# A change to a kernel

A Trainium2 kernel in raw Bass. Each change is traced through the code before it is run; then its result is given, and at the end why.

## The inputs

From the reference program:

~~~python
D_MODEL = 1024
BATCH = 1
SEQ = 256
DEPTH = 2
PLE_DIM = 256
NSA_HEADS = 8
NSA_HEAD_DIM = 64
NSA_GROUPS = 2
NSA_Q_PER_GROUP = NSA_HEADS // NSA_GROUPS
CMP_BLOCK = 32
CMP_STRIDE = 16
CMP_HIDDEN = 4 * NSA_HEAD_DIM
SLC_BLOCK = 64
N_SELECT = 16
WINDOW = 512
Q_BLOCK = 128
RET_HEADS = 4
RET_HEAD_DIM = 128
RET_CHUNK = 128
ROPE_BASE = 10000.0
D_FF = 4 * D_MODEL
EPS = 1e-6
MASK_VALUE = -1e30
FORCE_SCORE = 1e4
NSA_Q_W = NSA_HEADS * NSA_HEAD_DIM
NSA_KV_W = NSA_GROUPS * NSA_HEAD_DIM
NSA_GATE_W = 3 * NSA_HEADS
RET_W = RET_HEADS * RET_HEAD_DIM
IN_SPLITS = (NSA_Q_W, NSA_KV_W, NSA_KV_W, NSA_KV_W, NSA_KV_W, NSA_KV_W, NSA_KV_W, NSA_GATE_W,
             RET_W, RET_W, RET_W, RET_W, D_MODEL, D_MODEL)
D_IN = sum(IN_SPLITS)
HEAD_DIM = 64
MIX_WIDTH = D_MODEL
SB_WIDTH = MIX_WIDTH // 2
SB_HEADS = SB_WIDTH // HEAD_DIM
SSM_WIDTH = MIX_WIDTH - SB_WIDTH
SSM_GROUP = 16
SSM_GROUPS = SSM_WIDTH // SSM_GROUP
SSM_STATE = 64
DSA_HEADS = MIX_WIDTH // HEAD_DIM
def setup_inputs(seed=0):
    out = dict(first_inputs(seed))
    for name, value in second_inputs(seed + 1).items():
        if name != "x":
            out[name + "_2"] = value
    return out
def setup_inputs(seed=0):
    import zlib
    import numpy as np
    out = dict(_drawn_inputs(seed))
    spreads = {}
    factors = {'nsa_q_norm': 3.943,
     'nsa_k_norm': 3.636,
     'cmp_pos_k': 6.391,
     'cmp_pos_v': 2.844,
     'norm_ple': 3.099,
     'ssm_log_dt_2': 45.424,
     'ssm_lam_re_2': 64.0,
     'ssm_lam_im_2': 41.56,
     'ssm_b_re_2': 58.056,
     'ssm_b_im_2': 51.784,
     'ssm_c_re_2': 50.904,
     'ssm_c_im_2': 56.312,
     'ssm_b_glu_2': 53.031}
    for name, (base, spread) in spreads.items():
        noise = np.random.default_rng([zlib.crc32(name.encode()), seed]).standard_normal(out[name].shape)
        drawn = base * np.exp(spread * noise) if base else spread * noise
        out[name] = __import__('jax').numpy.asarray(drawn.astype(out[name].dtype))
    for name, factor in factors.items():
        out[name] = (out[name] * factor).astype(out[name].dtype)
    return out
~~~

## The kernel

This version passes the check below. Parts that the changes do not touch are left out, as marked.

~~~python
from contextlib import ExitStack
import numpy as np
import concourse.bass as bass
from concourse import mybir
F32 = mybir.dt.float32
F32R = mybir.dt.float32r
ALU = mybir.AluOpType
ACT = mybir.ActivationFunctionType
AX_X = mybir.AxisListType.X
P = 128
S = 256
TT = S // P
# ... lines 13 to 17 left out
BANK = 512
# ... lines 19 to 22 left out
HEADS, DH, GROUPS = 8, 64, 2
NCMP, CMP_STRIDE, CMP_LEN, CMP_HID = 16, 16, 32, 256
Z_Q, Z_KC, Z_VC, Z_KS, Z_VS, Z_KW, Z_VW, Z_GATE = 0, 512, 640, 768, 896, 1024, 1152, 1280
# ... lines 26 to 35 left out
IDX_HEADS, IDX_DIM, TOPK = 8, 32, min(256, S // 4)
# ... lines 37 to 52 left out
def constants():
# ... lines 54 to 56 left out
        lo, hi = CONST_AT[name]
# ... lines 58 to 75 left out
    put("cos", np.cos(ang.astype(np.float64)))
    put("sin", np.sin(ang.astype(np.float64)))
    put("own_rows", i[:, None] // 32 == np.arange(4)[None])
    put("suffix", i[:, None] >= i[None, :])
    put("ones", np.ones((P, P)))
    put("strict_keep", i[:, None] < i[None, :])
    put("strict_add", np.where(i[:, None] < i[None, :], 0.0, MASKED))
    put("rel", np.arange(S)[None, :] - P - i[:, None])
    put("fold", i[:, None] % 32 == np.arange(32)[None])
    return c
WIDE = [f"c{c}t{t}" for c in range(5) for t in range(TT)]
WIDE += [f"c{c}t{t}" for c in (5, 6, 7) for t in range(TT)] + ["c8t0", "o0", "c8t1"]
WIDE += [f"c9t{t}" for t in range(TT)] + ["o1", "yr0", "yr1"]
WIDE += [f"c10t{t}" for t in range(TT)] + [f"f{n}" for n in range(FB // 2)] + [f"g{n}" for n in range(4)]
# ... lines 90 to 96 stand in the diff
    order = [f"{pre}ff1.0"]
    for n in range(1, 8):
        order += [f"{pre}ff1.{n}", f"{pre}ff2.{n - 1}"]
# ... lines 100 to 104 left out
def _mlp_names(pre, n, kind):
    return [f"{pre}{kind}{i}" for i in range(n)]
# ... lines 107 to 137 left out
    def __init__(self, sem, per_layer, start=0):
        self.sem, self.per_layer, self.start = sem, per_layer, start
# ... lines 140 to 148 left out
        self.where, self.count, self.last = where, {}, None
    def up(self, signal, by=1):
        self.count[signal] = self.count.get(signal, 0) + by
        self.last = signal
        return signal.sem
    def at(self, signal, n):
        return self.where.value(signal, n)
# ... lines 156 to 160 left out
class Line:
    def __init__(self, banks, names, ready, saved):
        self.banks, self.names, self.ready, self.saved, self.at = banks, names, ready, saved, 0
    def next(self, name):
        assert self.names[self.at] == name, (self.names[self.at], name)
        self.at += 1
        return self.banks[(self.at - 1) % 2], self.at
    def nth_save(self, name):
        return self.names.index(name) + 3
# ... lines 170 to 174 left out
        self.mm, self.tp, self.next_tile, self.tile_done = mm, tp, next_tile, tile_done
# ... lines 176 to 187 left out
def program(nc, ctx, I, out):
# ... lines 189 to 208 left out
    psum = ctx.enter_context(nc.psum_tensor("psum", [P, 8 * BANK], F32))
    bank = [psum[:, b * BANK:(b + 1) * BANK] for b in range(8)]
    scores = psum[:, 4 * BANK:8 * BANK]
# ... lines 212 to 234 left out
    def part(lo, width, pattern=None, **sizes):
        ap = work[:, lo:lo + width]
        return ap.rearrange(pattern, **sizes) if pattern else ap
    qT = part(0, 1024, "p (b t) -> p b t", t=S)
    yaT = qT
# ... lines 240 to 250 left out
    for kind, j0, nj, place in W1_PARTS:
# ... lines 252 to 256 left out
    vz = part(7776, 256, "p (h d) -> p h d", d=DH)
    kcT = part(10784, 64, "p (g n) -> p g n", g=GROUPS)
    qn = part(6240, 1024, "p (t n) -> p t n", t=TT)
    pc = part(6240, 512, "p (t h n) -> p t h n", t=2, n=32)
    pcT = part(6752, 512, "p (b t) -> p b t", t=P)
# ... lines 262 to 267 left out
    ptb = [v.rearrange("p (b t) -> p b t", t=P) for v in (part(4096, 2048), tmp[:, 0:2048], part(4096, 2048))]
# ... lines 269 to 272 left out
    mx, sums, wts = tiny[:, 120:136], tiny[:, 136:152], tiny[:, 152:168]
# ... lines 274 to 316 left out
    BATCHES = [(0, 0, 4), (1, 0, 2), (1, 2, 2)]
    def batch_heads(b):
        _, h0, nh = BATCHES[b]
        return [4 * g + h for g in range(GROUPS) for h in range(h0, h0 + nh)]
    def batch_view(b):
        keys = (BATCHES[b][0] + 1) * P
# ... lines 323 to 329 left out
    def pe_kit(pe, st, wide_, aux_, tiles, splits, places):
        tile = {"at": 0, "owed": 0}
        def mm(o, lhsT, rhs, start, stop, signal=None):
            ins = pe.matmul(o, lhsT, rhs, start=start, stop=stop)
            if signal:
                ins.then_inc(st.up(signal), 1)
            elif tile["owed"]:
                ins.then_inc(st.up(tile_used, tile["owed"]), tile["owed"])
                tile["owed"] = 0
        def tp(o, in_, n=P, signal=None):
            ins = pe.transpose(o, in_, ident[0:n, 0:n])
            if signal:
                ins.then_inc(st.up(signal), 1)
            elif tile["owed"]:
                ins.then_inc(st.up(tile_used, tile["owed"]), tile["owed"])
                tile["owed"] = 0
        def next_tile(name, k, m):
            n = tile["at"]
            assert tiles[n] == name
            pe.wait_ge(tile_in[n % RING].sem, st.at(tile_in[n % RING], 16 * (n // RING + 1)))
            tile["at"] += 1
# ... lines 351 to 353 left out
        def turn_rows(names, source, ready=None, counts=(0, 0)):
# ... lines 355 to 398 left out
        def units_by_tile(line, names, w, col=0):
# ... lines 400 to 413 left out
            lo = w_lo[(tile["at"] - 1) % RING][:, 0:k * m].rearrange("p (k n) -> p k n", k=k)
# ... lines 415 to 438 left out
        def mlp(pre, turns, between=None, second_token=None, between_at=3):
# ... lines 440 to 455 left out
            def turn_hidden():
                for t in range(TT):
                    pe.wait_ge(wide_.saved.sem, st.at(wide_.saved, wide_.nth_save(f"{pre}f{t}")))
# ... lines 459 to 499 left out
            def ff2(n):
# ... lines 501 to 503 left out
                for q in range(4):
                    t, c = divmod(q, 2)
                    for k in range(4):
# ... lines 507 to 509 left out
                        tok, col = slice(t * P, (t + 1) * P), slice(c * BANK, (c + 1) * BANK)
# ... lines 511 to 524 left out
            assert tile["at"] == len(tiles) and not tile["owed"]
        return Kit(mm, tp, next_tile, tile_done, turn_rows, rows_by_tile, units_by_tile, rows_by_split, mlp, finish,
                   turn_token, project, next_split, wait_split, products)
    def pe_layer(pe, st):
        wide_, aux_ = wide.again(WIDE), aux.again(AUX)
        kit = pe_kit(pe, st, wide_, aux_, TILES, SPLITS, PLACES)
        mm, tp, next_tile, tile_done = kit.mm, kit.tp, kit.next_tile, kit.tile_done
        turn_rows, rows_by_tile = kit.turn_rows, kit.rows_by_tile
        def chunk(c, between=None, pieces={}):
            kit.rows_by_split(wide_, [f"c{c}t{t}" for t in range(TT)], f"in{c}", ht_split, (2, 4),
                              min(BANK, D_IN - c * BANK), between, pieces)
        def score_batch(b):
            t, h0, nh = BATCHES[b]
            view, keys = batch_view(b)
            if b:
                pe.wait_ge(exp_ready.sem, st.at(exp_ready, b))
            for n in range(nh):
                for kind in range(2):
                    for g in range(GROUPS):
                        last = n == nh - 1 and kind == g == 1
                        mm(view[:, (g * nh + n) * 2 + kind, :], qT[64 * g:64 * g + 64, h0 + n, t * P:(t + 1) * P],
                           kT[64 * g:64 * g + 64, kind, 0:keys], True, True, scores_ready if last else None)
        def turn_probs(b, n):
            if n == 0:
                pe.wait_ge(probs_ready.sem, st.at(probs_ready, b + 1))
            bk, nth = aux_.next(f"pt{b}.{n}")
            pe.wait_ge(aux_.saved.sem, st.at(aux_.saved, nth))
            for k in range(4):
# ... lines 553 to 572 stand in the diff
            for n, col in enumerate(pair):
                for t in range(TT):
                    tp(b[:, n * S + t * P:n * S + (t + 1) * P], z[:, t, col:col + P],
                       signal=aux_.ready if n == t == 1 else None)
        pe.wait_ge(small_in.sem, st.at(small_in, 16 * 9))
        b, nth = aux_.next("cols")
# ... lines 579 to 582 left out
        for c in range(3):
            chunk(c)
        pe.wait_ge(wide_.saved.sem, st.at(wide_.saved, wide_.nth_save("c1t1")))
        turn_pair("zc", (Z_KC, Z_VC))
        chunk(3)
        pe.wait_ge(aux_.saved.sem, st.at(aux_.saved, aux_.nth_save("zc")))
        pe.wait_ge(w1_in.sem, st.at(w1_in, 16 * len(W1_PARTS)))
        for kind in range(2):
# ... lines 591 to 603 left out
        pe.wait_ge(aux_.saved.sem, st.at(aux_.saved, aux_.nth_save("part1")))
        b, nth = aux_.next("hid")
        pe.wait_ge(aux_.saved.sem, st.at(aux_.saved, nth))
        for n in range(4):
            kind, half = divmod(n, 2)
# ... lines 609 to 611 left out
        pe.wait_ge(aux_.saved.sem, st.at(aux_.saved, aux_.nth_save("k")))
        score_batch(0)
        def compress():
            pe.wait_ge(aux_.saved.sem, st.at(aux_.saved, aux_.nth_save("hid")))
# ... lines 616 to 618 left out
            for kind in range(2):
                for half in range(2):
                    mm(b[:, kind * DH:(kind + 1) * DH], hidT[:, kind, half, :], w2[:, kind, half, :],
                       half == 0, half == 1, aux_.ready if kind == half == 1 else None)
        chunk(5, compress)
        def turn_compressed_key():
            pe.wait_ge(kc_ready.sem, st.at(kc_ready, 1))
            pe.wait_ge(aux_.saved.sem, st.at(aux_.saved, aux_.nth_save("w2")))
            b, nth = aux_.next("kcT")
            pe.wait_ge(aux_.saved.sem, st.at(aux_.saved, nth))
            tp(b[:, 0:P], kcd.rearrange("p u d -> p (u d)"), signal=aux_.ready)
        def compressed_scores(t):
# ... lines 631 to 640 stand in the diff
            pe.wait_ge(aux_.saved.sem, st.at(aux_.saved, nth))
            for n in range(4):
                tp(b[:, n * P:(n + 1) * P], pc[:, n // 2, 4 * (n % 2):4 * (n % 2) + 4, :].rearrange("p h n -> p (h n)"),
# ... lines 644 to 648 left out
        def turn_rotated(n):
            if n == 0:
                pe.wait_ge(rope_ready.sem, st.at(rope_ready, 1))
            a, t = divmod(n, 2)
            b, nth = aux_.next(f"rot{n}")
            pe.wait_ge(aux_.saved.sem, st.at(aux_.saved, nth))
            for h in range(RH):
                lo = (Z_RQ, Z_RK)[a] + h * RD
                tp(b[:, h * P:(h + 1) * P], z[:, t, lo:lo + RD], signal=aux_.ready if h == 3 else None)
        def retention_scores():
            pe.wait_ge(aux_.saved.sem, st.at(aux_.saved, aux_.nth_save("rot3")))
            pe.wait_ge(exp_ready.sem, st.at(exp_ready, 3))
            for h in range(RH):
                o = scores[:, h * BANK:h * BANK + 384]
                mm(o[:, 0:S], qkT[:, 1, h, 0:P], qkT[:, 0, h, :], True, True)
                mm(o[:, S:384], qkT[:, 1, h, P:S], qkT[:, 0, h, P:S], True, True, scores_ready if h == RH - 1 else None)
        def turn_p():
            b, nth = aux_.next("pT")
            pe.wait_ge(aux_.saved.sem, st.at(aux_.saved, nth))
            for k in range(2):
# ... lines 669 to 682 stand in the diff
        chunk(7, None, {(0, 1): lambda: compressed_scores(0), (0, 4): lambda: compressed_scores(1)})
        score_batch(2)
        chunk(8, first_token_values, {(0, 1): turn_compressed_probs, (0, 4): lambda: turn_probs(1, 0),
# ... lines 686 to 690 left out
        chunk(9, retention_scores, pieces)
        o, nth = wide_.next("o1")
# ... lines 693 to 696 left out
        for t in range(TT):
            o, nth = wide_.next(f"yr{t}")
            pe.wait_ge(wide_.saved.sem, st.at(wide_.saved, nth))
            for h in range(RH):
                v = [z[:, m, Z_RV + h * RD:Z_RV + (h + 1) * RD] for m in range(TT)]
                terms = [(inner[:, h, 0:P], v[0])] if t == 0 else [(inner[:, h, P:S], v[0]), (inner[:, h, S:384], v[1])]
                for n, (a, vv) in enumerate(terms):
# ... lines 704 to 711 stand in the diff
                pe.wait_ge(up_saved.sem, st.at(up_saved, first + n - 3))
            for k in range(4):
                if between and k == 2:
                    between()
                mm(scores[:, n * BANK:(n + 1) * BANK], xT[:, k, t * P:(t + 1) * P], w[:, k, c * BANK:(c + 1) * BANK],
                   k == 0, k == 3, up_ready if k == 3 else None)
        def turn_mixed(n):
            t, c = divmod(n, 2)
# ... lines 720 to 722 left out
            for k in range(4):
                lo = (4 * c + k) * P
                tp(b[:, k * P:(k + 1) * P], rows_t[:, t, lo:lo + P], signal=aux_.ready if k == 3 else None)
# ... lines 726 to 737 left out
        pe.wait_ge(aux_.saved.sem, st.at(aux_.saved, aux_.nth_save("yr1")))
# ... lines 739 to 769 left out
    def act_rsqrt(st, act, dst, src, scale, eps, signal=None, power=-0.5):
# ... lines 771 to 777 left out
    def act_norm(st, act, signal=None, power=-0.5, squares=gate_t):
# ... lines 779 to 782 left out
    def act_split(st, act, tiles, splits, name, halves=(0, 1)):
# ... lines 784 to 786 left out
        for h in halves:
            place = places[name][h]
# ... lines 789 to 802 left out
        n, nth = tiles.index(name), splits.index(name)
        signal, _ = lower_digits(name, splits)
# ... lines 805 to 809 left out
    def hidden_pairs(name):
        kind, _, num = name.rpartition(".")
        return (2 * int(num), 2 * int(num) + 1) if kind.endswith("ff1") else ()
    def act_relu(st, act, src, at, tok, signal):
        hi, h = (v[:, at, tok] for v in (hid_hi, hid_f))
        act.activation(h, src, ACT.Relu).then_inc(st.up(signal), 1)
# ... lines 816 to 819 left out
    def act_mlp_by_token(st, act, wide_, pre, tiles, splits):
        def save_rows(t):
            b, nth = wide_.next(f"{pre}f{t}")
            act.wait_ge(wide_.ready.sem, st.at(wide_.ready, nth))
            act.activation(hid_rows[t], b, ACT.Copy).then_inc(st.up(wide_.saved), 1)
# ... lines 825 to 832 left out
    def act_mlp(st, act, wide_, pre, tiles, splits, done=0):
        order = _mlp_tiles(pre)
        for here, ahead in list(zip(order, order[1:]))[done:]:
            if here != f"{pre}ff1.1" or not done:
                act_split(st, act, tiles, splits, ahead)
            for f in hidden_pairs(here):
# ... lines 839 to 842 left out
                act.activation(h, b, ACT.Relu).then_inc(st.up(wide_.saved), 1)
# ... lines 844 to 846 left out
                act.activation(hi, h, ACT.Copy).then_inc(st.up(hid_hi_ready), 1)
# ... lines 848 to 855 left out
    def dve_mlp(st, dve, pre, tiles, splits, done=0):
# ... lines 857 to 865 left out
    def act_layer(act, st):
        wide_, aux_ = wide.again(WIDE), aux.again(AUX)
        def save_half(c, t):
# ... lines 869 to 871 left out
            act.activation(z[:, t, c * BANK:c * BANK + m], b[:, 0:m], ACT.Copy, scale=nrr[:, t:t + 1]).then_inc(st.up(wide_.saved), 1)
# ... lines 873 to 875 left out
        def exps(b):
            nh = len(batch_heads(b))
            view, keys = batch_view(b)
            act.wait_ge(max_ready.sem, st.at(max_ready, b + 1))
            e = rows[:, :].rearrange("p (i n) -> p i n", n=keys)
            for n in range(2 * nh):
                act.activation(e[:, n, :], view[:, n, :], ACT.Exp, bias=mx[:, n:n + 1],
                                     accum_out=sums[:, n:n + 1]) \
                    .then_inc(st.up(exp_ready if n == 2 * nh - 1 else act_step), 1)
# ... lines 885 to 899 left out
        hid, nth = aux_.banks[aux_.names.index("hid") % 2], aux_.names.index("hid") + 1
# ... lines 901 to 904 left out
        act.activation(he, hu, ACT.Sigmoid, scale=2.0 * (2.0 / np.pi) ** 0.5).then_inc(st.up(gelu_gate), 1)
# ... lines 906 to 911 left out
        kv, nth = aux_.banks[aux_.names.index("w2") % 2], aux_.names.index("w2") + 1
        act.wait_ge(aux_.ready.sem, st.at(aux_.ready, nth))
        act.activation(kcs, kv[:, 0:DH], ACT.Square, accum_out=kss).then_inc(st.up(act_step), 1)
# ... lines 915 to 917 left out
        for u in range(2):
            act.activation(kcd[:, u, :], kv[:, 0:DH], ACT.Copy, scale=krr).then_inc(st.up(kc_ready if u else act_step), 1)
# ... lines 920 to 927 left out
            .then_inc(st.up(cmp_exp), 1)
        save_half(7, 1)
        act_split(st, act, TILES, SPLITS, "in9")
# ... lines 931 to 937 stand in the diff
        act.wait_ge(st.last.sem, st.reached())
        act.activation(z[:, :, Z_MA:Z_MB], z[:, :, Z_MA:Z_MB], ACT.Sigmoid).then_inc(st.up(merge_ready), 1)
        save_half(9, 0)
        act.wait_ge(scores_ready.sem, st.at(scores_ready, 4))
        act_split(st, act, TILES, SPLITS, "in10", (0,))
        save_half(9, 1)
# ... lines 944 to 950 stand in the diff
            act.activation(z[:, t, Z_RQ:Z_RQ + 512], b, ACT.Copy).then_inc(st.up(wide_.saved), 1)
        act.wait_ge(st.last.sem, st.reached())
        act.activation(sq[:, :, 0:512], z[:, :, Z_RQ:Z_RQ + 512], ACT.Square).then_inc(st.up(yr_sq), 1)
# ... lines 954 to 967 left out
        for n in range(4):
# ... lines 969 to 971 left out
            act.activation(hi, h, ACT.Copy).then_inc(st.up(ht_high), 1)
# ... lines 973 to 985 left out
    def dve_layer(dve, st):
        wide_, aux_ = wide.again(WIDE), aux.again(AUX)
# ... lines 988 to 991 left out
        def copy(o, a):
            return dve.tensor_copy(o, a)
        def split_turned(names, gain, first=0):
            for n, name in enumerate(names):
# ... lines 996 to 1002 left out
                copy(hi, h).then_inc(st.up(dve_step), 1)
                dve.wait_ge(st.last.sem, st.reached())
                tt(lo, h, hi.bitcast(F32), ALU.subtract).then_inc(st.up(ht_split), 1)
        def maxima(b):
            t, nh = BATCHES[b][0], len(batch_heads(b))
            view, keys = batch_view(b)
            dve.wait_ge(scores_ready.sem, st.at(scores_ready, b + 1))
            diag = view[:, :, t * P:(t + 1) * P]
            tt(diag, diag, bc(K["causal"], 1, 2 * nh), ALU.add).then_inc(st.up(dve_step), 1)
            dve.wait_ge(st.last.sem, st.reached())
            dve.tensor_reduce(mx[:, 0:2 * nh], view, AX_X, ALU.max, negate=True).then_inc(st.up(max_ready), 1)
        def probabilities(b):
            t, h0, per_group = BATCHES[b]
            nh = len(batch_heads(b))
            _, keys = batch_view(b)
            dve.wait_ge(exp_ready.sem, st.at(exp_ready, b + 1))
            dve.reciprocal(wts[:, 0:2 * nh], sums[:, 0:2 * nh]).then_inc(st.up(dve_step), 1)
# ... lines 1020 to 1025 left out
            tt(e, e, bc(wts[:, 0:2 * nh], 2, keys), ALU.mult).then_inc(st.up(probs_ready), 1)
        def save_probs(b, n):
            bk, nth = aux_.next(f"pt{b}.{n}")
            dve.wait_ge(aux_.ready.sem, st.at(aux_.ready, nth))
            copy(ptb[b][:, 4 * n:4 * n + 4, :].rearrange("p b t -> p (b t)"), bk).then_inc(st.up(aux_.saved), 1)
        b, nth = aux_.next("cols")
        dve.wait_ge(aux_.ready.sem, st.at(aux_.ready, nth))
        copy(cols, b[:, 0:64]).then_inc(st.up(aux_.saved), 1)
        dve.wait_ge(st.last.sem, st.reached())
        split_turned([f"n{n}" for n in range(4)], C_MIX)
        for l in range(2):
            copy(cols_turned[64 - 64 * l:128 - 64 * l, :], cols[64 * l:64 * l + 64, :]).then_inc(st.up(dve_step), 1)
        dve.wait_ge(st.last.sem, st.reached())
        b, nth = aux_.next("zc")
# ... lines 1040 to 1064 left out
        for n, (col, r0, nh) in enumerate(((Z_KS, 12, 2), (Z_KW, 16, 2))):
            v = z[:, :, col:col + nh * DH].rearrange("p t (h d) -> p t h d", d=DH)
            tt(v, v, bc(rr[:, :, r0:r0 + nh], 3, DH), ALU.mult).then_inc(st.up(heads_ready if n == 1 else dve_step), 1)
        for kind in range(2):
            b, nth = aux_.next(f"part{kind}")
            dve.wait_ge(aux_.ready.sem, st.at(aux_.ready, nth))
            copy(hidp[:, kind, :], b[:, 0:CMP_HID]).then_inc(st.up(aux_.saved), 1)
        for t in range(TT):
            b, nth = aux_.next(f"q{t}")
            dve.wait_ge(aux_.ready.sem, st.at(aux_.ready, nth))
            tsc(qT[:, :, t * P:(t + 1) * P], b.rearrange("p (k t) -> p k t", t=P), cols[:, C_Q:C_Q + 1], ALU.mult,
                DH ** -0.5, ALU.mult).then_inc(st.up(aux_.saved), 1)
        b, nth = aux_.next("k")
        dve.wait_ge(aux_.ready.sem, st.at(aux_.ready, nth))
        tsc(kT.rearrange("p k t -> p (k t)"), b, cols[:, C_K:C_K + 1], ALU.mult).then_inc(st.up(aux_.saved), 1)
        b, nth = aux_.next("hid")
# ... lines 1081 to 1089 left out
        b, nth = aux_.next("w2")
        dve.wait_ge(kc_ready.sem, st.at(kc_ready, 1))
        tt(vz, bc(b[:, DH:2 * DH], 1, 4), bc(K["own_rows"], 2, DH), ALU.mult).then_inc(st.up(aux_.saved), 1)
        save_probs(0, 0)
        save_probs(0, 1)
        b, nth = aux_.next("kcT")
# ... lines 1096 to 1132 left out
        b, nth = aux_.next("pcT")
        dve.wait_ge(aux_.ready.sem, st.at(aux_.ready, nth))
        copy(pcT.rearrange("p b t -> p (b t)"), b).then_inc(st.up(aux_.saved), 1)
# ... lines 1136 to 1141 left out
        for n in range(4):
            a, t = divmod(n, 2)
            b, nth = aux_.next(f"rot{n}")
            dve.wait_ge(aux_.ready.sem, st.at(aux_.ready, nth))
            copy(qkT[:, a, :, t * P:(t + 1) * P], b.rearrange("p (h t) -> p h t", t=P)).then_inc(st.up(aux_.saved), 1)
        b, nth = aux_.next("pT")
        dve.wait_ge(aux_.ready.sem, st.at(aux_.ready, nth))
        copy(pT.rearrange("p k t -> p (k t)"), b).then_inc(st.up(aux_.saved), 1)
        probabilities(2)
        save_probs(2, 0)
        save_probs(2, 1)
        dve.wait_ge(scores_ready.sem, st.at(scores_ready, 4))
        tt(inner, scores.rearrange("p (h n) -> p h n", n=BANK)[:, :, 0:384],
# ... lines 1155 to 1164 stand in the diff
            .then_inc(st.up(yr_ss), 1)
        dve.wait_ge(silu_ready.sem, st.at(silu_ready, 1))
        sg = tmp[:, 0:1024].rearrange("p (t n) -> p t n", t=TT)
# ... lines 1168 to 1175 left out
        for n in range(4):
            t, c = divmod(n, 2)
# ... lines 1178 to 1180 left out
            if n == 1:
                for t in range(TT):
                    b, nth = aux_.next(f"yr{t}")
                    dve.wait_ge(aux_.ready.sem, st.at(aux_.ready, nth))
                    copy(yrT[:, :, t * P:(t + 1) * P], b.rearrange("p (h t) -> p h t", t=P)).then_inc(st.up(aux_.saved), 1)
# ... lines 1186 to 1194 left out
        def split_mixed(n):
# ... lines 1196 to 1200 left out
            copy(hi, b4).then_inc(st.up(dve_step), 1)
# ... lines 1202 to 1224 left out
        for n in range(4):
# ... lines 1226 to 1228 left out
            tt(xv, xv, scores[:, n * BANK:(n + 1) * BANK], ALU.add).then_inc(st.up(out_saved), 1)
# ... lines 1230 to 1253 left out
        for n in range(4):
            c, t = divmod(n, 2)
            dve.wait_ge(wide_.saved.sem, st.at(wide_.saved, wide_.nth_save(f"g{n}")))
# ... lines 1257 to 1262 left out
    def pool_layer(pool, st):
# ... lines 1264 to 1268 left out
        pool.wait_ge(chunks.saved.sem, st.at(chunks.saved, chunks.nth_save("c4t1")))
        t4 = [tmp[:, n * 512:(n + 1) * 512].rearrange("p (t h d) -> p t h d", t=TT, d=64) for n in range(4)]
        cos, sin = (bc(K[n].rearrange("p (t d) -> p t d", t=TT), 2, RH) for n in ("cos", "sin"))
        for a, col in enumerate((Z_RQ, Z_RK)):
# ... lines 1273 to 1333 left out
    qiT = part(3584, 512, "p (b t) -> p b t", t=S)
    kiz = part(4096, 1024, "p (h t) -> p h t", t=S)
    relu_ = part(5120, 2048)
# ... lines 1337 to 1358 left out
    idx_ready, idx_relu, idx_summed = sig("idx_ready"), sig("idx_relu"), sig("idx_summed")
# ... lines 1360 to 1365 left out
    DSA_GROUPS = [(0, 0, 8), (1, 0, 4), (1, 4, 4), (1, 8, 4), (0, 8, 8), (1, 12, 4)]
# ... lines 1367 to 1371 left out
    def group_scores(g):
        keys = (DSA_GROUPS[g][0] + 1) * P
        return scores[:, 1024 * (g % 2):1024 * (g % 2) + 1024].rearrange("p (i n) -> p i n", n=keys), keys
    def slots(g):
        _, h0, nh = DSA_GROUPS[g]
        return [h0 + 2 * n for n in range(nh // 2)] + [h0 + 2 * n + 1 for n in range(nh // 2)]
    def group_out(g, *tables):
        t, h0, nh = DSA_GROUPS[g]
# ... lines 1380 to 1386 left out
    def sp_tail(sp):
# ... lines 1388 to 1409 left out
        for n, name in enumerate(TILES2):
            sp.wait_ge(tile_used.sem, where.value(tile_used, n + 1))
            kind, _, num = name.rpartition(".")
# ... lines 1413 to 1432 left out
        for n in range(2 * TT):
            t, c = divmod(n, 2)
            col = slice(c * BANK, (c + 1) * BANK)
# ... lines 1436 to 1438 left out
    def pe_tail(pe, st):
        wide_, aux_ = wide.again(WIDE2), aux.again(AUX2)
        kit = pe_kit(pe, st, wide_, aux_, TILES2, SPLITS2, PLACES2)
        mm, tp, next_tile, tile_done = kit.mm, kit.tp, kit.next_tile, kit.tile_done
        def sb_scores(batch):
# ... lines 1444 to 1447 left out
            for hl in range(4):
                blk, r = (4 * batch + hl) // 2, slice(64 * (hl % 2), 64 * (hl % 2) + 64)
# ... lines 1450 to 1512 left out
        b, nth = wide_.next("kk")
# ... lines 1514 to 1532 left out
        b, nth = wide_.next("kk2")
# ... lines 1534 to 1541 left out
        pe.wait_ge(wide_.saved.sem, st.at(wide_.saved, wide_.nth_save("sk1")))
# ... lines 1543 to 1548 left out
        b, nth = wide_.next("sv1")
# ... lines 1550 to 1555 left out
        pe.wait_ge(wide_.saved.sem, st.at(wide_.saved, wide_.nth_save("kk2")))
        pe.wait_ge(ca_placed.sem, st.at(ca_placed, 8))
        ssm_out(0)
        pe.wait_ge(wide_.saved.sem, st.at(wide_.saved, wide_.nth_save("sv1")))
# ... lines 1560 to 1613 left out
        kiw, nth = wide_.next("kiw")
        pe.wait_ge(wide_.saved.sem, st.at(wide_.saved, nth))
        b, nth = wide_.next("qi")
# ... lines 1617 to 1634 left out
        def index_scores(t):
            if t == 0:
                pe.wait_ge(kiz_ready.sem, st.at(kiz_ready, 1))
                pe.wait_ge(wide_.saved.sem, st.at(wide_.saved, wide_.nth_save("qi")))
            else:
# ... lines 1640 to 1646 stand in the diff
        w = next_tile("ds2", KT, BANK)
        kit.units_by_tile(wide_, ["dk"], w)
        b, nth = wide_.next("dv")
        pe.wait_ge(wide_.saved.sem, st.at(wide_.saved, nth))
# ... lines 1651 to 1659 left out
        def dsa_scores(g):
            t, _, _ = DSA_GROUPS[g]
            view, keys = group_scores(g)
            if g < 2:
                pe.wait_ge(idx_relu.sem, st.at(idx_relu, 2))
                pe.wait_ge(wide_.saved.sem, st.at(wide_.saved, wide_.nth_save("dq1")))
            else:
                pe.wait_ge(dsc_read.sem, st.at(dsc_read, g - 1))
            if g > 2:
                pe.wait_ge(wide_.saved.sem, st.at(wide_.saved, wide_.nth_save("dq2" if g == 3 else "dq3")))
# ... lines 1670 to 1685 left out
        def weigh_values(g):
            t, h0, nh = DSA_GROUPS[g]
# ... lines 1688 to 1691 left out
            place = {h: n for n, h in enumerate(slots(g))}
            for hl in range(nh):
                h = h0 + hl
                for kt in range(t + 1):
                    blk = place[h] * (t + 1) + kt
# ... lines 1697 to 1699 left out
        def turn_out(g):
            t, h0, nh = DSA_GROUPS[g]
            o, nth = wide_.next(f"dt{g}")
            pe.wait_ge(wide_.saved.sem, st.at(wide_.saved, max(nth, wide_.nth_save(f"do{g}"))))
# ... lines 1704 to 1706 left out
        def project_out(t, ks, group, between=None):
            pe.wait_ge(wide_.saved.sem, st.at(wide_.saved, wide_.nth_save(f"dt{group}")))
# ... lines 1709 to 1720 left out
        def query_unit(b, blk, signal=None):
# ... lines 1722 to 1724 left out
        b, nth = wide_.next("dq2")
# ... lines 1726 to 1731 left out
        b, nth = wide_.next("dq3")
# ... lines 1733 to 1737 left out
        pe.wait_ge(aux_.saved.sem, st.at(aux_.saved, aux_.nth_save(aux_.names[-1])))
# ... lines 1739 to 1769 left out
    def act_tail(act, st):
        wide_, aux_ = wide.again(WIDE2), aux.again(AUX2)
        norm = [0]
        def save(name, dst, lo=0, hi=BANK, scale=1.0, rows_=slice(0, P), last=True):
# ... lines 1774 to 1798 left out
        def place(dst, src, signal):
# ... lines 1800 to 1826 left out
        act.activation(magtab[:, :, 1:NCH], bc(R[P_M4], 2, NCH - 1), ACT.Copy).then_inc(st.up(mag_placed), 1)
# ... lines 1828 to 1830 left out
        b, nth = wide_.next("kk2")
# ... lines 1832 to 1834 left out
        for w, lo, to, n in shifts:
# ... lines 1836 to 1842 left out
        def softplus_parts(batch):
# ... lines 1844 to 1848 left out
            act.activation(z4, v, ACT.Copy).then_inc(st.up(act_step), 1)
# ... lines 1850 to 1856 left out
        def save_ao(batch):
            b, nth = wide_.next(f"s{'AB'[batch]}")
            act.wait_ge(wide_.ready.sem, st.at(wide_.ready, nth))
            act.activation(ht_hi[:, 2 * batch:2 * batch + 2, :].rearrange("p k t -> p (k t)"), b, ACT.Copy).then_inc(st.up(act_step), 1)
            act.activation(flat(aoT[:, 2 * batch:2 * batch + 2, :]), b, ACT.Copy).then_inc(st.up(wide_.saved), 1)
# ... lines 1862 to 1877 left out
        def y_gate(half):
            act.wait_ge(ygelu_arg.sem, st.at(ygelu_arg, half + 1))
            g = ge[:, half * BANK:(half + 1) * BANK]
            act.activation(g, g, ACT.Sigmoid, scale=2.0 * (2.0 / np.pi) ** 0.5).then_inc(st.up(ygelu_gate), 1)
        def y_place(half):
            act.wait_ge(aux_.saved.sem, st.at(aux_.saved, aux_.nth_save(f"y{half}")))
            for dst, src in y_pieces(half)[0:8]:
                act.activation(dst, src, ACT.Copy).then_inc(st.up(y_placed_act), 1)
# ... lines 1886 to 1894 left out
        for n in range(2):
            b, nth = wide_.next(f"glu{n}")
            act.wait_ge(wide_.ready.sem, st.at(wide_.ready, nth))
            for u in range(2):
                blk = 2 * n + u
# ... lines 1900 to 1912 left out
        b, nth = wide_.next("kiw")
        act.wait_ge(wide_.ready.sem, st.at(wide_.ready, nth))
        act.activation(wiT[32:40, :], b[32:40, 0:S], ACT.Copy, scale=IDX_DIM ** -0.5 * IDX_HEADS ** -0.5) \
            .then_inc(st.up(wi_rows), 1)
        act.wait_ge(kiz_zero.sem, st.at(kiz_zero, 1))
        for hl in range(4):
            act.activation(kiz[32 * hl:32 * hl + 32, hl, :], b[0:32, 0:S], ACT.Copy) \
                .then_inc(st.up(kiz_ready if hl == 3 else act_step), 1)
        q, nth = wide_.next("qi")
        act.wait_ge(wide_.ready.sem, st.at(wide_.ready, nth))
        act.wait_ge(wi_turned.sem, st.at(wi_turned, 1))
        act.activation(wi, bank[2][:, 0:16], ACT.Copy).then_inc(st.up(wide_.saved), 1)
        act.activation(flat(qiT), q, ACT.Copy).then_inc(st.up(wide_.saved), 1)
        def index_relu(t):
            act.wait_ge(idx_ready.sem, st.at(idx_ready, t + 1))
# ... lines 1928 to 1934 stand in the diff
        for f in range(2):
            src = b[64 * f:64 * f + 64, :].rearrange("p (u t) -> p u t", t=S)
            for r in range(2):
                act.activation(dkT[64 * r:64 * r + 64].rearrange("p (u f) t -> p f u t", f=2)[:, f], src, ACT.Copy) \
# ... lines 1939 to 1941 left out
        def save_dq(n):
            save(f"dq{n}", flat(dqT[:, 2 * n:2 * n + 2, :]), scale=DH ** -0.5)
        def dsa_exp(g):
            t, h0, nh = DSA_GROUPS[g]
            act.wait_ge(dmax_ready.sem, st.at(dmax_ready, g + 1))
            e = logit[g].rearrange("p (i n) -> p i n", i=nh)
            for n, h in enumerate(slots(g)):
                act.activation(e[:, n, :], e[:, n, :], ACT.Exp, bias=dmx[:, g, n:n + 1], accum_out=dsums[:, t, h:h + 1]) \
                    .then_inc(st.up(act_step if (n + 1) % (nh // 2) else dexp_ready), 1)
        def save_probs(g):
            act.wait_ge(dpt_ready.sem, st.at(dpt_ready, 2 * g + 2))
            act.activation(prob[g][:, BANK:2 * BANK], bank[3], ACT.Copy).then_inc(st.up(dpt_saved_act), 1)
# ... lines 1954 to 1985 left out
        wide_.at = wide_.names.index("B.f0")
# ... lines 1987 to 1993 left out
    def dve_tail(dve, st):
        wide_, aux_ = wide.again(WIDE2), aux.again(AUX2)
# ... lines 1996 to 2001 left out
        def copy(o, a):
            return dve.tensor_copy(o, a)
# ... lines 2004 to 2010 left out
        def split_turned(names):
            for n, name in enumerate(names):
# ... lines 2013 to 2017 left out
                copy(hi, b4).then_inc(st.up(dve_step), 1)
# ... lines 2019 to 2025 left out
        def add_mixed(t, c):
# ... lines 2027 to 2029 left out
            stt(xv, xv, ALPHA, scores[:, n * BANK:(n + 1) * BANK], ALU.mult, ALU.add).then_inc(st.up(dve_step), 1)
        def add_mlp(first, t, c):
# ... lines 2032 to 2034 left out
            stt(xv, xv, ALPHA, scores[:, n * BANK:(n + 1) * BANK], ALU.mult, ALU.add).then_inc(st.up(ff2_saved), 1)
# ... lines 2036 to 2294 left out
        def top_keys(t):
            keys = (t + 1) * P
# ... lines 2297 to 2324 left out
        def logits(g):
            t, _, nh = DSA_GROUPS[g]
            view, keys = group_scores(g)
# ... lines 2328 to 2341 left out
        def normalise(g):
            t, h0, nh = DSA_GROUPS[g]
# ... lines 2344 to 2399 left out
    def _(sp):
        sp.dma_start(x[:, :, :], I["x"][0].rearrange("(t p) n -> p t n", p=P)).then_inc(x_in.sem, 16)
        sp.dma_start(const[:, :], I["const"]).then_inc(const_in.sem, 16)
        for i in range(DEPTH):
# ... lines 2404 to 2421 left out
            for n, name in enumerate(TILES):
# ... lines 2423 to 2434 left out
                kind, _, num = name.partition(".")
# ... lines 2436 to 2506 left out
    I = {name[3:]: nc.dram_tensor(name, a.shape, mybir.dt.from_np(a.dtype), kind="ExternalInput").ap()
         for name, a in arrays.items()}
# ... lines 2509 to 2511 left out
~~~

## The check

Each version is built for the chip and then run in the instruction-level simulator with its race detector on. The run must end, and the outputs must be finite and agree with the reference within bounds. A version can fail by a data race, a semaphore race, a deadlock, NaN or inf, wrong values, a read of memory that it has not written, or a refusal by the build. The simulator fills memory that was never written with NaN and refuses most reads of bytes that still belong to an earlier tile. The race detector takes semaphore waits and drains, with what follows from them, as order. Queue order serves between TensorE's matmuls and transposes, except in the row-tile case below; on another engine it does not order a compute instruction's write after an earlier compute instruction's read, whatever the distance. It also counts as data races, when nothing orders them, two engines on one PSUM bank and 32-partition quadrant, reads included; two matmuls from different row tiles of one tiling mode into one bank and quadrant; and two Pool instructions in which different Q7 cores both read or both write the same 16 partitions, the cores being counted from each operand's start partition. A wait on an engine's compute instruction covers its earlier compute instructions. Most reads of SBUF or PSUM bytes last written under another tensor's name are refused, padding included.

## Change 1, to the kernel above

~~~diff
--- before.py
+++ after.py
@@ -90,7 +90,7 @@
 AUX = ["cols"] + [f"n{n}" for n in range(4)] + ["zc", "part0", "part1", "q0", "q1", "k", "hid", "w2", "pt0.0", "pt0.1", "kcT",
         "pt0.2", "pt0.3", "cmp0", "cmp1", "pcT"]
 AUX += [f"pt1.{n}" for n in range(4)] + [f"rot{n}" for n in range(4)] + ["pT"] + [f"pt2.{n}" for n in range(4)]
-AUX += ["ya0", "ya1", "yr0", "yr1"] + [f"m{n}" for n in range(4)] + [f"np{n}" for n in range(4)]
+AUX += ["yr0", "yr1"] + [f"m{n}" for n in range(4)] + [f"np{n}" for n in range(4)]
 AUX += [f"ple{n}" for n in range(4)]
 assert len(WIDE) % 2 == 0 and len(AUX) % 2 == 0, (len(WIDE), len(AUX))
 def _mlp_tiles(pre):
@@ -553,20 +553,22 @@
                 lo = (4 * n + k) * P
                 tp(bk[:, k * P:(k + 1) * P], rows[:, lo:lo + P], signal=aux_.ready if k == 3 else None)
         def weigh_values(b, o, last_signal):
-            t = BATCHES[b][0]
-            heads = batch_heads(b)
+            t, h0, nh = BATCHES[b]
             pe.wait_ge(aux_.saved.sem, st.at(aux_.saved, aux_.nth_save(f"pt{b}.3" if b else "pcT")))
-            for place, h in enumerate(heads):
-                g = h // 4
-                terms = [(pcT[:, 2 * t + h // 4, :], vz[:, h % 4, :])]
-                for kind, col in enumerate((Z_VS, Z_VW)):
-                    for kt in range(t + 1):
-                        blk = (place * 2 + kind) * (t + 1) + kt
-                        terms.append((ptb[b][:, blk, :], z[:, kt, col + g * DH:col + (g + 1) * DH]))
-                for n, (a, v) in enumerate(terms):
-                    last = n == len(terms) - 1
-                    mm(o[:, h * DH:(h + 1) * DH], a, v, n == 0, last,
-                       last_signal if last and h == heads[-1] else None)
+            for g in range(GROUPS):
+                for j in range(h0, h0 + nh, 2):
+                    k = (4 * g + j) // 2
+                    out = [o[64 * u:64 * u + 64, k * P:(k + 1) * P] for u in range(2)]
+                    for u in range(2):
+                        mm(out[u], vz[:, j + u, :], pcT[:, 2 * t + g, :], True, False)
+                    for kind, col in enumerate((Z_VS, Z_VW)):
+                        for kt in range(t + 1):
+                            v = z[:, kt, col + g * DH:col + (g + 1) * DH]
+                            last = kind == 1 and kt == t
+                            for u in range(2):
+                                blk = ((g * nh + j - h0 + u) * 2 + kind) * (t + 1) + kt
+                                mm(out[u], v, ptb[b][:, blk, :], False, last,
+                                   last_signal if last and g == u == 1 and j + 2 == h0 + nh else None)
         def turn_pair(name, pair):
             b, nth = aux_.next(name)
             pe.wait_ge(aux_.saved.sem, st.at(aux_.saved, nth))
@@ -631,10 +633,9 @@
             pe.wait_ge(aux_.saved.sem, st.at(aux_.saved, aux_.nth_save("kcT")))
             b, nth = aux_.next(f"cmp{t}")
             pe.wait_ge(aux_.saved.sem, st.at(aux_.saved, nth))
-            for h in range(HEADS):
-                g, hg = divmod(h, 4)
-                mm(b[:, h * 32:h * 32 + 32], qT[:, hg, t * P:(t + 1) * P], kcT[:, g, :], True,
-                   True, aux_.ready if h == HEADS - 1 else None)
+            o = b[:, 0:S].rearrange("p (g h n) -> p h g n", g=GROUPS, n=32)
+            for hg in range(4):
+                mm(o[:, hg], qT[:, hg, t * P:(t + 1) * P], kcT, True, True, aux_.ready if hg == 3 else None)
         def turn_compressed_probs():
             pe.wait_ge(cmp_ready.sem, st.at(cmp_ready, 1))
             b, nth = aux_.next("pcT")
@@ -669,14 +670,6 @@
                 for t in range(TT):
                     tp(b[:, k * S + t * P:k * S + (t + 1) * P], p_sb[:, t, k * P:(k + 1) * P],
                        signal=aux_.ready if k == t == 1 else None)
-        def turn_attended(t):
-            if t == 0:
-                pe.wait_ge(wide_.saved.sem, st.at(wide_.saved, wide_.nth_save("o1")))
-            b, nth = aux_.next(f"ya{t}")
-            pe.wait_ge(aux_.saved.sem, st.at(aux_.saved, nth))
-            for k in range(4):
-                tp(b[:, k * P:(k + 1) * P], z[:, t, Z_Q + k * P:Z_Q + (k + 1) * P],
-                   signal=aux_.ready if k == 3 else None)
         chunk(6, None, {(0, 5): lambda: turn_probs(0, 0), (0, 7): lambda: turn_probs(0, 1), (1, 1): turn_compressed_key,
                         (1, 3): lambda: turn_probs(0, 2), (1, 5): lambda: turn_probs(0, 3)})
         score_batch(1)
@@ -704,8 +697,8 @@
                     last = n == len(terms) - 1
                     mm(o[:, h * RD:(h + 1) * RD], a, vv, n == 0, last,
                        wide_.ready if last and h == RH - 1 else None)
-        chunk(10, None, {(0, 2): lambda: turn_attended(0), (0, 6): lambda: turn_attended(1)})
-        pe.wait_ge(aux_.saved.sem, st.at(aux_.saved, aux_.nth_save("ya1")))
+        chunk(10)
+        pe.wait_ge(wide_.saved.sem, st.at(wide_.saved, wide_.nth_save("o1")))
         def merge(w, xT, n, first, between=None):
             t, c = divmod(n, 2)
             if first:
@@ -931,7 +924,8 @@
         save_half(8, 0)
         b, nth = wide_.next("o0")
         act.wait_ge(wide_.ready.sem, st.at(wide_.ready, nth))
-        act.activation(z[:, 0, Z_Q:Z_Q + 512], b, ACT.Copy).then_inc(st.up(wide_.saved), 1)
+        act.activation(yaT[:, :, 0:P], b.rearrange("p (k t) -> p k t", t=P), ACT.Copy) \
+            .then_inc(st.up(wide_.saved), 1)
         act.wait_ge(aux_.ready.sem, st.at(aux_.ready, aux_.names.index("pt1.3") + 1))
         exps(2)
         save_half(8, 1)
@@ -944,7 +938,8 @@
         act_split(st, act, TILES, SPLITS, "in10", (1,))
         b, nth = wide_.next("o1")
         act.wait_ge(wide_.ready.sem, st.at(wide_.ready, nth))
-        act.activation(z[:, 1, Z_Q:Z_Q + 512], b, ACT.Copy).then_inc(st.up(wide_.saved), 1)
+        act.activation(yaT[:, :, P:S], b.rearrange("p (k t) -> p k t", t=P), ACT.Copy) \
+            .then_inc(st.up(wide_.saved), 1)
         for t in range(TT):
             b, nth = wide_.next(f"yr{t}")
             act.wait_ge(wide_.ready.sem, st.at(wide_.ready, nth))
@@ -1155,10 +1150,6 @@
            K["decay"].rearrange("p (h n) -> p h n", h=RH), ALU.mult).then_inc(st.up(inner_saved), 1)
         save_probs(2, 2)
         save_probs(2, 3)
-        for t in range(TT):
-            b, nth = aux_.next(f"ya{t}")
-            dve.wait_ge(aux_.ready.sem, st.at(aux_.ready, nth))
-            copy(yaT[:, :, t * P:(t + 1) * P], b.rearrange("p (h t) -> p h t", t=P)).then_inc(st.up(aux_.saved), 1)
         dve.wait_ge(yr_sq.sem, st.at(yr_sq, 1))
         dve.tensor_reduce(yss.rearrange("p (t h) -> p t h", t=TT),
                                 sq[:, :, 0:512].rearrange("p t (h d) -> p t h d", d=RD), AX_X, ALU.add) \
@@ -1640,7 +1631,8 @@
                 pe.wait_ge(idx_relu.sem, st.at(idx_relu, 1))
             keys = (t + 1) * P
             for h in range(IDX_HEADS):
-                mm(scores[:, h * keys:(h + 1) * keys], qiT[:, h // 4, t * P:(t + 1) * P], kiz[:, h % 4, 0:keys],
+                r, lo = slice(32 * (h % 4), 32 * (h % 4) + 32), h % 4 * BANK + h // 4 * keys
+                mm(scores[:, lo:lo + keys], qiT[r, h // 4, t * P:(t + 1) * P], kiz[r, h % 4, 0:keys],
                    True, True, idx_ready if h == IDX_HEADS - 1 else None)
         pe.wait_ge(ff2_saved.sem, st.at(ff2_saved, 4))
         index_scores(0)
@@ -1928,7 +1920,8 @@
             if t:
                 act.wait_ge(idx_summed.sem, st.at(idx_summed, 1))
             n = IDX_HEADS * (t + 1) * P
-            act.activation(relu_[:, 0:n], scores[:, 0:n], ACT.Relu).then_inc(st.up(idx_relu), 1)
+            act.activation(relu_[:, 0:n].rearrange("p (b a n) -> p a b n", b=2, a=4),
+                           scores.rearrange("p (a b n) -> p a b n", a=4, n=(t + 1) * P)[:, :, 0:2], ACT.Relu).then_inc(st.up(idx_relu), 1)
         index_relu(0)
         b, nth = wide_.next("dk")
         act.wait_ge(wide_.ready.sem, st.at(wide_.ready, nth))
~~~

### Trace

**Step 1. Hunks in order.**
- AUX: `ya0`, `ya1` leave the aux line.
- `weigh_values`: operands swapped; output is [64 dims, 128 tokens] at partitions 64u, columns k*128 of a wide bank.
- `compressed_scores`: eight N=32 matmuls become four N=64 matmuls with a strided output in an aux bank.
- `turn_attended` removed; `chunk(10)` loses its pieces; the wait before `merge` becomes `wide_.saved` at `o1`.
- ACT `o0` and `o1` saves: destination z becomes `yaT` (= `qT`, work columns 0 to 1023).
- DVE `ya` copies removed.
- `index_scores`: K=128 becomes K=32 row tiles, spread over banks 4 to 7.
- `index_relu`: permuted read of `scores`, permuted write of `relu_`.

**Step 2. Aux line.** Does the removal break bank parity? `return self.banks[(self.at - 1) % 2], self.at`: two names leave, so `yr0` keeps its parity and the length stays even, as `assert len(WIDE) % 2 == 0 and len(AUX) % 2 == 0` requires. The producer `next` calls (PE `turn_attended`) and the saver (DVE loop) go together, so `ready` and `saved` each lose two per layer. On PE, `yr0` now follows `pt2.3`, and DVE's order is the same. The signal construction for per-layer counts is left out.

**Step 3. weigh_values indices.** `BATCHES` is (0,0,4), (1,0,2), (1,2,2).
- First trip, b=0, g=0, j=0: k=0; out[0] is partitions 0-63 and out[1] is 64-127, both columns 0-127. blk for u=0, kind=0, kt=0 is 0; the old place 0 gives 0.
- Middle trip, b=1, g=1, j=0: k=2; u=1, kind=0, kt=1: ((2+0+1)*2+0)*2+1 = 13. The old place of head 5 in [0,1,4,5] is 3, giving (6+0)*2+1 = 13.
- Last trip, b=2, g=1, j=2: k=3; u=1, kind=1, kt=1: 15.

Head 4g+j+u belongs at feature 64h, that is block h//2, partition half h%2: k and u exactly. Batches 1 and 2 fill k = 0,2 and then k = 1,3 of `o1`. The contraction of `vz[:, j + u, :]` with `pcT[:, 2 * t + g, :]` is over (h, n) rows, as before, with the product transposed.

**Step 4. Written bits.** Does the start of u=1 clear u=0's open group? Both are in one bank. The Trainium skill's PSUM page puts the zero region at the bank times the quadrants written. u=0 covers quadrants 0-1 and u=1 covers 2-3, so they are independent. The start of k=1 clears quadrants where k=0's groups have already ended. Both halves contract 128 rows, so they are column tiles, not different row tiles. Output partition 64 is a legal column tile start; widths are 64 stationary columns and 128 moving. The signal falls on kind=1, kt=t, g=u=1, last j: the last matmul issued.

**Step 5. compressed_scores.** `o[:, hg]` addresses columns g*128 + hg*32 + n; the old column was h*32 with h=4g+hg, the same place. `kcT` is [128,2,32], 64 moving columns in (g,n) order, matching the output. The old code contracted all 128 rows against `kcT[:, g, :]`, so joining both g changes no term. Each is a complete start/stop matmul; a bit clear leaves the data. The signal at hg=3 is on the last one.

**Step 6. yaT overwriting qT.** Can ACT write `yaT[:, :, 0:P]` while PE still reads `qT` for token tile 0? Those readers are `score_batch(0)` and `compressed_scores(0)` (in chunk 7). `weigh_values(0)` sits in `first_token_values`, passed to chunk 8, later in PE order. ACT waits `wide_.ready` for `o0`, and a wait covers earlier PE work. `score_batch(2)` reads only `t=1` columns, P to S, which are different bytes. For `o1` the last reader of P to S, `score_batch(2)`, precedes chunk 8, while `o1` comes after chunk 9. The DVE writes of `qT` were ordered before the PE reads by `nth_save("k")`. Whether another view shares work columns 0 to 1023 cannot be told; lines 240-250 are left out.

The ACT copy reads [128,4,128] from one bank and writes [128,4,128] fp32: equal shapes, legal operands.

**Step 7. Waits lost with ya.** PE formerly waited for `ya1`, saved by DVE after its `inner` read of `scores`. Can `merge` now overwrite banks 4-7 under that read? `weigh_values(2)` waits `nth_save("pt2.3")`; DVE saves pt2.3 after `tt(inner, scores...`, so that wait covers the read.

Does `merge` see `yaT` complete? `wide_.nth_save("o1")` is waited after `chunk(10)`, and ACT's `o0` save is earlier on ACT.

DVE also lost its waits on `ya` ready, which had shown that PE was done with `ptb[1]` in `tmp`. Its next wait is `yr_sq`, raised by ACT after the `yr1` save, hence after PE's `o1` matmuls. `sg` in `tmp` therefore remains ordered.

Could the new wait deadlock? ACT's `o1` save depends on PE's `o1` matmuls, issued before chunk 10, with no dependence on PE's later work visible.

**Step 8. index_scores banks.** t=0, keys=128: h=0 goes to 0 (bank 4), h=3 to 1536 (bank 7), h=4 to 128 (bank 4), h=7 to 1664. t=1, keys=256: h=0 at 0, h=5 at 512+256=768, h=7 at 1792 to 2047. Each row tile h%4 owns one bank, so no two row tiles meet in a bank and quadrant. `qiT[r]` and `kiz[r, h % 4]` both start at 32*(h%4); ACT writes `kiz[32 * hl:32 * hl + 32, hl, :]`, so the omitted rows were the zeroed ones.

t=0 now also touches banks 6 and 7. Could their ff2 sums still be in use? `pe.wait_ge(ff2_saved.sem, st.at(ff2_saved, 4))` stands directly before, and each `add_mlp` reads one of four banks. t=1 waits `idx_relu` 1, and `dsa_scores` waits `idx_relu` 2.

Is one signal on h=7 enough? The TensorE page says matmuls finish in program order even when tiled, and the check's wait covers earlier instructions.

**Step 9. index_relu.** t=0: `scores` as a=4, b=4, n=128; `[:, :, 0:2]` reads a*512 + b*128, exactly what was written. t=1: b=2, n=256, every column. The output index (4b+a)*n is head h = 4(h//4)+h%4, the old order. Shapes are [128,4,2,n] on both sides, three free dimensions, within the four-dimensional operand form. No unwritten column is read.

**Step 10. Weighing.** No printed line yields a fault. The riskiest new access is ACT's early write into `qT` space for tile 0, closed against PE reads by the `wide_.ready` wait on `o0`. Next is the row tiling into banks 6 and 7, closed against the ff2 sums by `ff2_saved` 4 and between the row tiles by `h % 4 * BANK`. The residual risk lies in left-out aliases. The forecast is a pass.

Verdict before the run: it passes the check (chance of passing: 86 in 100).

### Result

The version passed the check. It also gave the right result on a Trainium2 chip.

## Why change 1 passed

A near version failed with a data race:

~~~text
PsumBankConflict: PSUM bank conflict (core 0): PE WRITE(psum) and the earlier PE WRITE(psum) both use PSUM bank 4, partitions 0-31, and nothing orders them: the earlier instruction is PE instruction #6116 and engine PE is only synchronized with PE instructions through #6115. PSUM collision: two Tensor Engine matmuls from different row tiles (stationary operands at SBUF partitions 0 and 64, tiling mode 32x128) write the same PSUM bank quadrant (partitions 0-127 and 0-127) without ordering. The PE array runs different row tiles of one tiling mode concurrently; on trn2 this is NRT error 1004 (PSUM_COLLISION) at 4 or more fp32 columns per matmul and silently wrong sums at 1-2 columns.
[cut]
~~~

From that version to this one:

~~~diff
--- before.py
+++ after.py
@@ -1631,8 +1631,8 @@
                 pe.wait_ge(idx_relu.sem, st.at(idx_relu, 1))
             keys = (t + 1) * P
-            for n, h in enumerate((0, 5, 2, 7, 4, 1, 6, 3) if t == 0 else (0, 3, 5, 6, 1, 2, 4, 7)):
-                r = slice(32 * (h % 4), 32 * (h % 4) + 32)
-                mm(scores[:, h * keys:(h + 1) * keys], qiT[r, h // 4, t * P:(t + 1) * P], kiz[r, h % 4, 0:keys],
-                   True, True, idx_ready if n == IDX_HEADS - 1 else None)
+            for h in range(IDX_HEADS):
+                r, lo = slice(32 * (h % 4), 32 * (h % 4) + 32), h % 4 * BANK + h // 4 * keys
+                mm(scores[:, lo:lo + keys], qiT[r, h // 4, t * P:(t + 1) * P], kiz[r, h % 4, 0:keys],
+                   True, True, idx_ready if h == IDX_HEADS - 1 else None)
         pe.wait_ge(ff2_saved.sem, st.at(ff2_saved, 4))
         index_scores(0)
@@ -1921,5 +1921,6 @@
                 act.wait_ge(idx_summed.sem, st.at(idx_summed, 1))
             n = IDX_HEADS * (t + 1) * P
-            act.activation(relu_[:, 0:n], scores[:, 0:n], ACT.Relu).then_inc(st.up(idx_relu), 1)
+            act.activation(relu_[:, 0:n].rearrange("p (b a n) -> p a b n", b=2, a=4),
+                           scores.rearrange("p (a b n) -> p a b n", a=4, n=(t + 1) * P)[:, :, 0:2], ACT.Relu).then_inc(st.up(idx_relu), 1)
         index_relu(0)
         b, nth = wide_.next("dk")
~~~

The place most likely to break is `index_scores`. Slicing `qiT` and `kiz` to 32 rows turns each full-height matmul into one of four row tiles, at stationary partitions 0, 32, 64 and 96. The message and the Trainium skill's PSUM page state the rule: different row tiles of one tiling mode may not write one bank and quadrant unordered.

The line that keeps it right is `lo = h % 4 * BANK + h // 4 * keys`. Row tile h % 4 gets its own bank, and heads h and h+4, which share a bank, share a row tile. The second hunk makes `index_relu` read that layout and restore head order in `relu_`; at t=0 it skips the columns not written.

The near version kept `scores[:, h * keys:(h + 1) * keys]` and only spread the issue order. At t=0 keys is 128, so heads 0 to 3 all lie in bank 4. The order `(0, 5, 2, 7, ...)` issues head 0 (partition 0) and then head 2 (partition 64) into that bank, with one matmul between. The message gives bank 4, partitions 0 and 64 and mode 32x128, so this is likely the pair: at t=1 bank 4 holds only heads 0 and 1. Distance in the queue is not order across row tiles.

The trace in hindsight. The forecast was right. Step 8 decided it: its banks and columns recount correctly, and "Each row tile h%4 owns one bank" is exactly what separates this version from the near one. Step 9 rightly follows the permuted read and write. 

Step 6 rested partly on left-out lines: the body of `first_token_values` and the other views of work columns 0 to 1023. So did step 7, for where `weigh_values(2)` is called, and step 2, for the construction of the signals. The pass settles these doubts for the simulator, the alias of `yaT` with other views included. The chip run shows a right result but does not by itself prove every ordering.

To carry over. When a matmul's contraction is cut to 32-row slices at different start partitions, list the PSUM bank each row tile writes. Where two different row tiles of one tiling mode share a bank and quadrant, look for a real ordering between them, since putting other matmuls of that mode between them in the queue gives none.
